# A change to a kernel

A Trainium2 kernel in Tile for eight cores. Each change is traced through the code before it is run; then its result is given, and at the end why.

## The inputs

From the reference program:

~~~python
D_MODEL = 1024
BATCH = 1
SEQ = 512
DEPTH = 2
N_MIXERS = 2
FOURIER_GROUPS = 4
FOURIER_GROUP_DIM = D_MODEL // FOURIER_GROUPS
RET_HEADS = 4
RET_QK_DIM = D_MODEL // RET_HEADS
RET_V_DIM = 2 * RET_QK_DIM
RET_CHUNK = 128
ROPE_BASE = 10000.0
D_FF = -(-8 * D_MODEL // (3 * 256)) * 256
EPS = 1e-6
kernel_name = "hybrid_fourier_retention_adaln_encoder"
_drawn_inputs = setup_float32
def setup_float32(seed: int = 0) -> dict:
    key = jax.random.key(0)
    ks = jax.random.split(key, 14)
    D, F = D_MODEL, D_FF
    n_four = len(range(0, DEPTH, N_MIXERS))
    n_ret = len(range(1, DEPTH, N_MIXERS))
    ret_in_w = 2 * RET_HEADS * RET_QK_DIM + 2 * RET_HEADS * RET_V_DIM
    ret_v_w = RET_HEADS * RET_V_DIM
    nrm = lambda k, shape, s: jax.random.normal(k, shape, jnp.float32) * s
    return {
        "x": nrm(ks[0], (BATCH, SEQ, D), 1.0),
        "c": nrm(ks[1], (BATCH, D), 1.0),
        "w_ada": nrm(ks[2], (DEPTH, D, 6 * D), 0.5 * D ** -0.5),
        "b_ada": nrm(ks[3], (DEPTH, 6 * D), 0.01),
        "norm_mix_g": 1.0 + nrm(ks[4], (DEPTH, D), 0.02),
        "norm_ffn_g": 1.0 + nrm(ks[5], (DEPTH, D), 0.02),
        "w_fourier_out": nrm(ks[6], (n_four, D, D), D ** -0.5),
        "w_ret_in": nrm(ks[7], (n_ret, D, ret_in_w), D ** -0.5),
        "w_ret_out": nrm(ks[8], (n_ret, ret_v_w, D), ret_v_w ** -0.5),
        "w_ffn_in": nrm(ks[9], (DEPTH, D, 2 * F), D ** -0.5),
        "w_ffn_out": nrm(ks[10], (DEPTH, F, D), F ** -0.5),
        "final_norm_g": 1.0 + nrm(ks[11], (D,), 0.02),
        "w_ada_final": nrm(ks[12], (D, 2 * D), 0.5 * D ** -0.5),
        "b_ada_final": nrm(ks[13], (2 * D,), 0.01),
    }
def setup_float32(seed=0):
    import zlib
    import numpy as np
    out = dict(_drawn_inputs(seed))
    spreads = {}
    factors = {'b_ada': 3.445,
     'norm_mix_g': 6.683,
     'norm_ffn_g': 6.915,
     'final_norm_g': 2.977,
     'b_ada_final': 4.284}
    for name, (base, spread) in spreads.items():
        noise = np.random.default_rng([zlib.crc32(name.encode()), seed]).standard_normal(out[name].shape)
        drawn = base * np.exp(spread * noise) if base else spread * noise
        out[name] = __import__('jax').numpy.asarray(drawn.astype(out[name].dtype))
    for name, factor in factors.items():
        out[name] = (out[name] * factor).astype(out[name].dtype)
    return out
def setup_inputs():
    return {k: jnp.asarray(v).astype(jnp.bfloat16) for k, v in setup_float32(0).items()}
~~~

## The kernel

This version passes the check below. Lines that stand in the diff are not repeated here, as marked.

~~~python
from contextlib import ExitStack
import numpy as np
import ml_dtypes
import concourse.bass as bass
from concourse import mybir
from concourse.replica_groups import get_cc_xor_peer_info
BF = mybir.dt.bfloat16
F32 = mybir.dt.float32
I32 = mybir.dt.int32
ACT = mybir.ActivationFunctionType
ALU = mybir.AluOpType
GROUPS = [list(range(8))]
EPS = 1e-6
FT = [(0, 128), (128, 128), (256, 96)]
def input_shard_spec():
    all3 = ("core_a", "core_b", "hbm")
    return {
        "w_ada_final": (None, all3),
        "w_ffn_out": (None, all3, None),
        "w_ret_out": (None, ("core_a", "core_b"), None),
    }
def _tables():
    bf = ml_dtypes.bfloat16
    n = np.arange(256)
    ang = 2 * np.pi * ((n[:, None] * n[None, :]) % 256) / 256
    dft = np.stack([np.cos(ang), -np.sin(ang)], 0) / 16.0
    dft = dft.reshape(2, 2, 128, 256).transpose(2, 0, 1, 3).reshape(128, 1024)
    common = np.concatenate([np.eye(128), dft], 1).astype(bf)
    inv = 10000.0 ** (-np.arange(128) / 128.0)
    lgf = np.log1p(-np.exp2(-5.0 - np.arange(4)))
    lgb = lgf[::-1]
    seq = np.zeros((8, 128, 4, 2, 64))
    dc = np.zeros((8, 128, 32))
    mask = np.zeros((8, 128, 2, 4, 128))
    rope = np.zeros((8, 128, 2, 2, 128))
    j = np.arange(128)
    toks = lambda e, a: 64 * (j // 16) + 32 * a + 16 * e + j % 16
    for c in range(8):
        t = np.arange(512)
        own = 64 * c + np.arange(64)
        th = 2 * np.pi * ((t[:, None] * own[None, :]) % 512) / 512
        s = np.stack([np.cos(th), np.sin(th)], 1) / np.sqrt(512.0)
        seq[c] = s.reshape(4, 128, 2, 64).transpose(1, 0, 2, 3)
        if c == 0:
            dc[c] = np.sqrt(512.0)
        h, e = c // 2, c % 2
        for a in range(2):
            q = toks(e, a)
            for st, (sa, se) in enumerate([(0, e), (0, 1 - e), (1, e), (1, 1 - e)]):
                d = q[None, :] - toks(se, sa)[:, None]
                mask[c, :, a, st] = np.exp(np.abs(d) * np.where(d >= 0, lgf[h], lgb[h])) / 16.0
            rope[c, :, a, 0] = np.cos(q[None] * inv[:, None])
            rope[c, :, a, 1] = np.sin(q[None] * inv[:, None])
    seqt = np.concatenate([seq.reshape(8, 128, 512), dc], 2).astype(bf)
    rett = np.concatenate([mask.reshape(8, 128, 1024), rope.reshape(8, 128, 512)], 2).astype(bf)
    return common, seqt, rett
def kernel(tc, ins, outs):
    nc = tc.nc
    out = outs[0]
    common_np, seq_np, ret_np = _tables()
    common_d = nc.inline_tensor(common_np, name="tab_common")
    seq_d = nc.inline_tensor(seq_np, name="tab_seq")
    ret_d = nc.inline_tensor(ret_np, name="tab_ret")
    pid = nc.sync.partition_id()
    vpid = nc.vector.partition_id()
    hd = pid // 2
    voff = (vpid % 2) * 16
    with tc.sbuf_pool(name="sb", bufs=1) as sb, tc.sbuf_pool(name="xp", bufs=1) as xp, tc.sbuf_pool(
        name="wk", bufs=2
    ) as wk, tc.psum_pool(name="pm", bufs=6) as pmain, tc.psum_pool(name="pq", bufs=2) as psmall, ExitStack() as stack:
        T = lambda name, shape, dt=BF, tag=None: sb.tile(shape, dt, name=name, tag=tag or name)
        W = lambda name, shape, dt=BF, tag=None: wk.tile(shape, dt, name=name, tag=tag or name)
        PM = lambda shape, dt=F32: pmain.tile(shape, dt, name="psm", tag="m")
        PQ = lambda shape, dt=F32: psmall.tile(shape, dt, name="psq", tag="s")
        mm = nc.tensor.matmul
        V, A = nc.vector, nc.scalar
        def load(dst, src, on=None, eng=None):
            d = (eng or nc.sync).dma_start(out=dst, in_=src)
            if on is not None:
                tc.add_manual_dep(
                    d.ins, on.ins.name, mybir.DependencyInfo(mybir.DependencyClass.Sync, mybir.DependencyReason.DATA), reason="load order"
                )
        vec2 = T("vec2", [32, 128])
        load(vec2[0:8, :], ins["c"][0].rearrange("(a p) -> a p", p=128))
        ident_t = T("ident_t", [128, 128])
        load(ident_t[:], common_d[:, 0:128], eng=nc.scalar)
# ... lines 87 to 94 stand in the diff
        xsrc = ins["x"][0].rearrange("(a p) d -> p a d", p=128)
        for k in range(0, 4, 2):
            load(xt[:, k : k + 2, :], xsrc[:, k : k + 2, :])
        vec1 = T("vec1", [128, 128])
        for l in range(2):
            load(vec1[48 * l : 48 * l + 48, :], ins["b_ada"][l].rearrange("(a p) -> a p", p=128), eng=nc.scalar)
        load(vec1[96:112, :], ins["norm_mix_g"].rearrange("l (a p) -> (l a) p", p=128), eng=nc.gpsimd)
        load(vec1[112:128, :], ins["norm_ffn_g"].rearrange("l (a p) -> (l a) p", p=128), eng=nc.gpsimd)
        load(vec2[8:24, :], ins["b_ada_final"].rearrange("(a p) -> a p", p=128), eng=nc.gpsimd)
        load(vec2[24:32, :], ins["final_norm_g"].rearrange("(a p) -> a p", p=128), eng=nc.gpsimd)
        seqt = T("seqt", [128, 544])
# ... lines 106 to 112 stand in the diff
        wfo = T("wfo", [128, 8, 1024])
        wfi, wfx = [], []
        for l in range(2):
            wfi.append(T(f"wfi{l}", [128, 2, 8, 352], tag=("wfi0", "ada0")[l]))
            wfx.append(T(f"wfx{l}", [128, 3, 1024], tag=("wfx0", "wfo")[l]))
        wadaf = T("wadaf", [128, 8, 256], tag="wfx0")
        wq = T("wq", [128, 8, 256])
        wkk = T("wkk", [128, 8, 256])
        wv = T("wv", [128, 8, 512])
        wg = T("wg", [128, 8, 512])
        wro = T("wro", [128, 4, 1024], tag="wfi0")
        rett = T("rett", [128, 1536], tag="dft_t")
        rsrc = ins["w_ret_in"][0].rearrange("(a p) f -> p a f", p=128)
        def load_ffn_in(l, t, on=None):
            src = ins["w_ffn_in"][l].rearrange("(a p) f -> p a f", p=128)
            load(wfi[l][:, t], src[:, :, bass.ds(pid * 352 + 2816 * t, 352)], on)
        def load_ffn_out(l, on=None):
            load(wfx[l][:, 0:2, :], ins["w_ffn_out"][l, 0:256, :].rearrange("(m p) d -> p m d", p=128), on)
            load(wfx[l][0:96, 2, :], ins["w_ffn_out"][l, 256:352, :], on)
        def loads_after(stage, on):
            if stage == "msa":
                src = ins["w_fourier_out"][0].rearrange("(a p) d -> p a d", p=128)
# ... lines 135 to 156 stand in the diff
                load_ffn_in(1, 1, on)
                load_ffn_out(1, on)
        ones = T("ones", [128, 128])
        nc.gpsimd.memset(ones[:], 1.0 / 1024.0)
        ones2 = T("ones2", [128, 128])
        nc.gpsimd.memset(ones2[:], 1.0 / 512.0)
        epsc = T("epsc", [128, 1], F32)
# ... lines 164 to 181 stand in the diff
            view = dst if isinstance(dst, tuple) else (dst, dst[:])
            recv = sem_of[view[0].name]
            inc = cc.remote_dma_broadcast_einops(view[1], src[:], remote_sem=recv, **pat)
            cc.wait_inc(recv, inc, acquire=[view[0][:]])
        def gather(dst, src):
            exchange(dst, src, repeat="R p f -> S p R f")
        def alltoall(dst, src):
            exchange(dst, src, rearrange="R P S F -> S P R F")
        def to_peer(dst, src):
            sem = sem_of[dst.name]
            for arm in tc.SwitchCoreId([mybir.EngineType.Pool], n=512):
                p = get_cc_xor_peer_info(arm.logical, 1, node_id_4=arm.node_id_4)
                cc.remote_dma(
                    dst[:], src[:], remote_sem=sem, pid=p.peer_pid, routing_id=p.peer_routing_id, dma_engine_mask=p.peer_dma_mask
                )
            cc.wait_inc(sem, 16, acquire=[dst[:]])
        stack.enter_context(
            tc.manual_schedule(engines={mybir.EngineType.PE, mybir.EngineType.Activation, mybir.EngineType.DVE})
        )
        def warm(n):
# ... lines 202 to 231 stand in the diff
            tiles = [(w, o) for w in parts for o in range(0, w.shape[2], 128)]
            for m, (w, o) in enumerate(tiles):
                for k in range(8):
                    mm(pr[:, m : m + 1], lhsT=w[:, k, o : o + 128], rhs=csil[:, k : k + 1], start=(k == 0), stop=(k == 7))
            return V.tensor_copy(out=dst[:], in_=pr[:, 0:n])
        def mods(recv, parts):
            s = T("s_" + recv.name, [128, recv.shape[2]], F32)
            i = ada_cols(s, parts)
            gather(recv, s)
            return i
        loads_after("msa", mods(mra[0], [adaA[0]]))
        ss = T("ss", [128, 4], F32)
        for t in range(4):
            if t % 2 == 0:
                junk = W("junk", [128, 1024], tag="ysend")
                A.activation(out=junk[:], in_=xt[:, t, :], func=ACT.Square, accum_out=ss[:, t : t + 1])
            else:
                junk = W("junkv", [128, 1024], tag="ysend")
                V.scalar_tensor_tensor(
                    out=junk[:], in0=xt[:, t, :], scalar=1.0, in1=xt[:, t, :], op0=ALU.mult, op1=ALU.mult, accum_out=ss[:, t : t + 1]
                )
        pv1 = PQ([128, 128], BF)
        nc.tensor.transpose(pv1[:], vec1[:], ident)
        pv2 = PQ([128, 32], BF)
        nc.tensor.transpose(pv2[:], vec2[:], ident[0:32, 0:32])
        px = PM([128, 8, 64], BF)
# ... lines 258 to 265 stand in the diff
        vt1 = T("vt1", [128, 128], F32)
        V.tensor_copy(out=vt1[:], in_=pv1[:])
        vt2 = T("vt2", [128, 32], F32)
        V.tensor_copy(out=vt2[:], in_=pv2[:])
        identf = T("identf", [128, 128], F32)
# ... lines 271 to 277 stand in the diff
            for j in range(4):
                c = 4 * half + j
                for t in range(4):
                    mm(p[:, j, :], lhsT=xt[:, t, 128 * c : 128 * c + 128], rhs=seqr[:, t, :], start=(t == 0), stop=(t == 3))
            pg.append(p)
        mod0 = T("mod0", [128, 48], F32)
        mod1 = T("mod1", [128, 48], F32)
        modf = T("modf", [128, 16], F32)
        def add_bias(dst, recv, bias):
            n = recv.shape[2]
            V.tensor_add(
                out=dst.rearrange("p (r m) -> p r m", m=n), in0=recv, in1=bias.rearrange("p (r m) -> p r m", m=n)
            )
        def gs_of(name, sc, ng):
            g = T(name, [128, 8], F32)
            V.scalar_tensor_tensor(out=g[:], in0=sc, scalar=1.0, in1=ng, op0=ALU.add, op1=ALU.mult)
            return g
        add_bias(mod0[:, 0:16], mra[0][:], vt1[:, 0:16])
        gs_mix0 = gs_of("gs_mix0", mod0[:, 8:16], vt1[:, 96:104])
        shd = T("shd", [128, 8], F32)
        V.tensor_scalar(out=shd[:], in0=mod0[:, 0:8], scalar1=seqt[:, 512:513], scalar2=None, op0=ALU.mult)
        gm = T("gm", [128, 8, 2, 64])
        V.tensor_tensor(
            out=gm[:, 0:4].rearrange("p c s t -> p c (s t)"), in0=pg[0][:],
            in1=gs_mix0[:, 0:4].unsqueeze(2).to_broadcast([128, 4, 128]), op=ALU.mult,
        )
        for j in range(4):
            A.activation(
                out=gm[:, 4 + j].rearrange("p s t -> p (s t)"), in_=pg[1][:, j, :], func=ACT.Copy, scale=gs_mix0[:, 4 + j : 5 + j]
            )
        for e in range(2):
            V.tensor_add(
                out=gm[:, 4 * e : 4 * e + 4, 0, 0:1], in0=gm[:, 4 * e : 4 * e + 4, 0, 0:1], in1=shd[:, 4 * e : 4 * e + 4].unsqueeze(2)
            )
        pf = [PM([128, 4, 64]) for _ in range(2)]
        for g in range(4):
            for m in range(2):
                for i, (kc, s) in enumerate([(0, 0), (0, 1), (1, 0), (1, 1)]):
                    mm(
                        pf[g // 2][:, 2 * (g % 2) + m, :], lhsT=dft[:, s, kc, 128 * m : 128 * m + 128], rhs=gm[:, 2 * g + kc, s, :],
                        start=(i == 0), stop=(i == 3),
                    )
# ... lines 320 to 351 stand in the diff
                self.pn = PQ([128, 32])
                for c in range(8):
# ... lines 354 to 360 stand in the diff
                if self.name == "fin":
                    i = V.tensor_tensor(
                        out=h[:].rearrange("p (j q) t -> p q j t", j=2), in0=t1[:].rearrange("p (q j) t -> p q j t", j=2),
                        in1=self.sh.rearrange("p (q j) -> p q j", j=2).unsqueeze(3).to_broadcast([128, 4, 2, 32]), op=ALU.add,
                    )
                else:
                    i = V.tensor_tensor(out=h[:], in0=t1[:], in1=bc(self.sh), op=ALU.add)
                self.h = h
                return i
            def keep(self):
                if self.src is not xr[self.a]:
                    A.copy(out=xr[self.a][:], in_=self.src[:])
            def send(self, dst):
                i = self.apply()
# ... lines 375 to 381 stand in the diff
                fsend = W("fsend", [128, 256])
                V.tensor_copy(out=fsend[:], in_=pt[:].rearrange("p j f -> p (j f)"))
                gather(fx[self.a], fsend)
        def slots_y(recv):
# ... lines 386 to 428 stand in the diff
                    last = A.activation(out=ysend[:, :, c, :], in_=src, func=ACT.Copy, scale=gate[:, c : c + 1])
# ... lines 430 to 436 stand in the diff
        def mix1():
            add_bias(mod1[:, 0:16], mra[1][:], vt1[:, 48:64])
            g = gs_of("gs_mix1", mod1[:, 8:16], vt1[:, 104:112])
# ... lines 440 to 465 stand in the diff
        vo = [T(f"vo{a}", [128, 512]) for a in range(2)]
        hq = [T(f"hq{a}", [128, 8, 128]) for a in range(2)]
        sgT = [T(f"sgT{a}", [128, 4, 128]) for a in range(2)]
        mask = rett[:, 0:1024].rearrange("p (a j t) -> p a j t", a=2, j=4)
        rope = rett[:, 1024:1536].rearrange("p (a s t) -> p a s t", a=2, s=2)
        def own_tokens(a):
# ... lines 472 to 482 stand in the diff
            V.tensor_tensor(out=t2[:], in0=p[:], in1=rope[:, a, 1, :].unsqueeze(1).to_broadcast([128, 2, 128]), op=ALU.mult)
# ... lines 484 to 490 stand in the diff
            if k0 == 0:
                pv[a] = PM([128, 512])
            for k in range(k0, k1):
                mm(pv[a][:], lhsT=hq[a][:, k, :], rhs=wv[:, k, :], start=(k == 0), stop=(k == 7))
        def store_v(a):
            i = A.copy(out=vo[a][:], in_=pv[a][:])
            to_peer(vp[a], vo[a])
            return i
        def proj_g(a, d0, d1):
            p = PM([128, d1 - d0, 128])
            for d in range(d0, d1):
                for k in range(8):
                    mm(p[:, d - d0, :], lhsT=wg[:, k, 128 * d : 128 * d + 128], rhs=hq[a][:, k, :], start=(k == 0), stop=(k == 7))
            A.activation(out=sgT[a][:, d0:d1, :], in_=p[:], func=ACT.Silu)
        ksrc = [ko[0], kp[0], ko[1], kp[1]]
        vsrc = [vo[0], vp[0], vo[1], vp[1]]
        sc = [T(f"sc{a}", [128, 4, 128]) for a in range(2)]
        z = [T(f"z{a}", [128, 4, 128]) for a in range(2)]
        ysq = [T(f"ysq{a}", [128, 4, 128]) for a in range(2)]
        gr = [T(f"gr{a}", [128, 128], F32) for a in range(2)]
        def scores(a):
            p = PM([128, 4, 128])
            for st in range(4):
                for f in range(2):
# ... lines 515 to 614 stand in the diff
~~~

## The check

Each version is built for the chip and then run in the instruction-level simulator with its race detector on. The run must end, and the outputs must be finite and agree with the reference within bounds. A version can fail by a data race, a semaphore race, a deadlock, NaN or inf, wrong values, a read of memory that it has not written, or a refusal by the build. The simulator fills memory that was never written with NaN and refuses most reads of bytes that still belong to an earlier tile. Tile gives a tile its slot at its first write; tiles of one tag take their slots in the order in which the code first writes them, while other ready work may be reordered; a deadlock over slots is found when the kernel is built.

## Change 1, to the kernel above

~~~diff
--- before.py
+++ after.py
@@ -87,8 +87,10 @@
         ident = ident_t[:]
         ada = [T(f"ada{l}", [128, 6144]) for l in range(2)]
         adaA = [t[:, 0:2048].rearrange("p (k f) -> p k f", k=8) for t in ada]
-        adaB = [ada[0][:, 2048:5120].rearrange("p (k f) -> p k f", k=8), ada[1][:, 2048:6144].rearrange("p (k f) -> p k f", k=8)]
-        adaG = ada[0][:, 5120:6144].rearrange("p (k f) -> p k f", k=8)
+        adaB1 = ada[1][:, 2048:6144].rearrange("p (k f) -> p k f", k=8)
+        adaG1 = ada[0][:, 2048:3072].rearrange("p (k f) -> p k f", k=8)
+        adaS2 = ada[0][:, 3072:5120].rearrange("p (k f) -> p k f", k=8)
+        adaG2 = ada[0][:, 5120:6144].rearrange("p (k f) -> p k f", k=8)
         adasrc = [ins["w_ada"][l].rearrange("(a p) d -> p a d", p=128) for l in range(2)]
         load(adaA[0], adasrc[0][:, :, bass.ds(pid * 256, 256)])
         xt = T("xt", [128, 4, 1024])
@@ -106,7 +108,7 @@
         load(seqt[:], seq_d[bass.ds(pid, 1)].rearrange("o p f -> (o p) f"))
         xown = T("xown", [64, 1024])
         load(xown[:], ins["x"][0, bass.ds(pid * 64, 64), :])
-        load(adaB[0], adasrc[0][:, :, bass.ds(pid * 384 + 2048, 384)])
+        load(adaG1, adasrc[0][:, :, bass.ds(pid * 128 + 2048, 128)])
         dft_t = T("dft_t", [128, 1024])
         load(dft_t[:], common_d[:, 128:1152])
         dft = dft_t[:].rearrange("p (s k f) -> p s k f", s=2, k=2)
@@ -135,22 +137,24 @@
                 for k in range(0, 8, 2):
                     load(wfo[:, k : k + 2, :], src[:, k : k + 2, :], on)
             elif stage == "msb":
-                load(adaG, adasrc[0][:, :, bass.ds(pid * 128 + 5120, 128)], on)
-                for t in range(2):
-                    load_ffn_in(0, t, on)
+                load(adaS2, adasrc[0][:, :, bass.ds(pid * 256 + 3072, 256)], on)
+                load(adaG2, adasrc[0][:, :, bass.ds(pid * 128 + 5120, 128)], on)
+                load_ffn_in(0, 0, on)
+            elif stage == "ms2":
+                load_ffn_in(0, 1, on)
             elif stage == "h0":
                 load_ffn_out(0, on)
                 load(adaA[1], adasrc[1][:, :, bass.ds(pid * 256, 256)], on)
+                load(wv[:], rsrc[:, :, bass.ds(hd * 512 + 2048, 512)], on)
                 load(wkk[:], rsrc[:, :, bass.ds(hd * 256 + 1024, 256)], on)
-                load(wv[:], rsrc[:, :, bass.ds(hd * 512 + 2048, 512)], on)
             elif stage == "y0a":
                 load(wq[:], rsrc[:, :, bass.ds(hd * 256, 256)], on)
                 load(rett[:], ret_d[bass.ds(pid, 1)].rearrange("o p f -> (o p) f"), on)
                 load(wg[:], rsrc[:, :, bass.ds(hd * 512 + 4096, 512)], on)
+                load(adaB1, adasrc[1][:, :, bass.ds(pid * 512 + 2048, 512)], on)
+            elif stage == "y0b":
+                load(wadaf[:], ins["w_ada_final"].rearrange("(a p) d -> p a d", p=128), on)
                 load(wro[:], ins["w_ret_out"][0].rearrange("(a p) d -> p a d", p=128), on)
-            elif stage == "y0b":
-                load(adaB[1], adasrc[1][:, :, bass.ds(pid * 512 + 2048, 512)], on)
-                load(wadaf[:], ins["w_ada_final"].rearrange("(a p) d -> p a d", p=128), on)
             elif stage == "hr":
                 load_ffn_in(1, 0, on)
             elif stage == "kv":
@@ -164,18 +168,18 @@
         nc.gpsimd.memset(epsc[:], EPS)
         warm_t = T("warm_t", [128, 512])
         nc.gpsimd.memset(warm_t[:], 0.0)
-        scr = T("scr", [128, 1], F32)
         X = lambda name, shape, dt=BF: xp.tile(shape, dt, name=name)
         mra = [X(f"mra{l}", [128, 8, 2], F32) for l in range(2)]
-        mrb = [X("mrb0", [128, 8, 3], F32), X("mrb1", [128, 8, 6], F32)]
-        mrg = X("mrg", [128, 8, 1], F32)
+        mrg = [X(f"mrg{i}", [128, 8, 1], F32) for i in range(2)]
+        mrs = X("mrs", [128, 8, 2], F32)
+        mrb1 = X("mrb1", [128, 8, 6], F32)
         hx = {n: [X(f"{n}{a}", [128, 8, 8, 32]) for a in range(2)] for n in ("h0_", "hr_", "hf_")}
         yx = {n: [X(f"{n}{a}", [128, 8, 256]) for a in range(2)] for n in ("y0_", "y1_")}
         rr = [X(f"rr{a}", [128, 8, 128]) for a in range(2)]
         kp = [X(f"kp{a}", [128, 256]) for a in range(2)]
         vp = [X(f"vp{a}", [128, 512]) for a in range(2)]
         fx = [X(f"fin{a}", [128, 8, 256]) for a in range(2)]
-        dsts = mra + mrb + [mrg] + sum(hx.values(), []) + sum(yx.values(), []) + rr + kp + vp + fx
+        dsts = mra + mrg + [mrs, mrb1] + sum(hx.values(), []) + sum(yx.values(), []) + rr + kp + vp + fx
         cc = stack.enter_context(tc.collective(replica_groups=GROUPS, shared_outs=[d[:] for d in dsts], sems=len(dsts)))
         sem_of = {d.name: s for d, s in zip(dsts, cc.sems)}
         def exchange(dst, src, **pat):
@@ -202,30 +206,18 @@
             p = PM([128, 256])
             for _ in range(n):
                 mm(p[:], lhsT=warm_t[:, 0:128], rhs=warm_t[:, 0:256], start=True, stop=True)
-        def act_table(func):
-            A.activation(out=scr[:], in_=epsc[:], func=func)
-        def newton(x):
-            n = x.shape[1]
-            y = W(f"rsy{n}", [128, n], F32)
-            t = W(f"rst{n}", [128, n], F32)
-            V.tensor_scalar(out=y[:].bitcast(I32), in0=x[:].bitcast(I32), scalar1=-0.5, scalar2=1597463007.0, op0=ALU.mult, op1=ALU.add)
-            for i in range(2):
-                dst = y if i == 0 else x
-                V.tensor_tensor(out=t[:], in0=y[:], in1=y[:], op=ALU.mult)
-                V.scalar_tensor_tensor(out=t[:], in0=t[:], scalar=-0.5, in1=x[:], op0=ALU.mult, op1=ALU.mult)
-                V.scalar_tensor_tensor(out=dst[:], in0=t[:], scalar=1.5, in1=y[:], op0=ALU.add, op1=ALU.mult)
-        def rsqrt(x, pn, on_act):
-            if on_act:
-                A.activation(out=x[:], in_=pn[:], func=ACT.Sqrt, bias=epsc[:, 0:1])
-                V.reciprocal(out=x[:], in_=x[:])
-            else:
-                V.tensor_scalar(out=x[:], in0=pn[:], scalar1=EPS, scalar2=None, op0=ALU.add)
-                newton(x)
+        def table_log():
+            A.preload_act_table_set("natural_log_exp_and_others")
+        def table_silu():
+            A.preload_act_table_set("silu_and_others")
+        def rsqrt(x, v, scale=1.0):
+            A.activation(out=x[:], in_=v[:], func=ACT.Ln, scale=scale, bias=epsc[:, 0:1])
+            A.activation(out=x[:], in_=x[:], func=ACT.Exp, scale=-0.5)
         pc = PQ([128, 8], BF)
         nc.tensor.transpose(pc[:], vec2[0:8, :], ident[0:8, 0:8])
         csil = T("csil", [128, 8])
         A.activation(out=csil[:], in_=pc[:], func=ACT.Silu)
-        act_table(ACT.Sqrt)
+        table_log()
         def ada_cols(dst, parts):
             n = dst.shape[1]
             pr = PQ([128, 8])
@@ -258,8 +250,7 @@
         for c in range(8):
             nc.tensor.transpose(px[:, c, :], xown[:, 128 * c : 128 * c + 128], ident[0:64, 0:64])
         rs = T("rs", [128, 4], F32)
-        V.tensor_scalar(out=rs[:], in0=ss[:], scalar1=1.0 / 1024.0, scalar2=EPS, op0=ALU.mult, op1=ALU.add)
-        newton(rs)
+        rsqrt(rs, ss, 1.0 / 1024.0)
         seqr = T("seqr", [128, 4, 128])
         for t in range(4):
             V.tensor_scalar(out=seqr[:, t, :], in0=seqt[:, 128 * t : 128 * t + 128], scalar1=rs[:, t : t + 1], scalar2=None, op0=ALU.mult)
@@ -271,7 +262,7 @@
         A.copy(out=identf[:], in_=ident)
         xT = T("xT", [128, 8, 64], F32)
         A.copy(out=xT[:], in_=px[:])
-        loads_after("msb", mods(mrb[0], [adaB[0]]))
+        loads_after("msb", mods(mrg[0], [adaG1]))
         pg = []
         for half in range(2):
             p = PM([128, 4, 128])
@@ -320,32 +311,35 @@
         fT = T("fT", [128, 8, 64])
         V.tensor_copy(out=fT[:, 0:4], in_=pf[0][:])
         A.copy(out=fT[:, 4:8], in_=pf[1][:])
-        add_bias(mod0[:, 16:40], mrb[0][:], vt1[:, 16:40])
-        gs_ffn0 = gs_of("gs_ffn0", mod0[:, 32:40], vt1[:, 112:120])
+        add_bias(mod0[:, 16:24], mrg[0][:], vt1[:, 16:24])
         pm = PM([128, 8, 64])
         mm(pm[:].rearrange("p c t -> p (c t)"), lhsT=warm_t[:, 0:128], rhs=warm_t[:], start=True, stop=False)
         for k in range(8):
             for c in range(8):
                 mm(pm[:, c, :], lhsT=wfo[:, k, 128 * c : 128 * c + 128], rhs=fT[:, k, :], start=False, stop=(k == 7 and c == 7))
         xr = [T("xr0", [128, 8, 32], F32), T("xr1", [128, 8, 32], F32)]
+        loads_after("ms2", mods(mrs, [adaS2]))
         bc = lambda v: v.unsqueeze(2).to_broadcast([128, 8, 32])
         class Norm:
-            def __init__(self, a, gs, sh, name, on_act):
-                self.a, self.gs, self.sh, self.name, self.on_act = a, gs, sh, name, on_act
+            def __init__(self, a, gs, sh, name):
+                self.a, self.gs, self.sh, self.name = a, gs, sh, name
                 self.src = xr[a]
-            def reduce(self, slots, acc):
-                p = PQ([128, 8, 32])
-                if acc:
-                    mm(p[:].rearrange("p c t -> p (c t)"), lhsT=identf[:], rhs=xr[self.a][:].rearrange("p c t -> p (c t)"), start=True, stop=False)
+            def begin(self):
+                self.p = PQ([128, 8, 32])
+                flat = lambda t: t[:].rearrange("p c t -> p (c t)")
+                mm(flat(self.p), lhsT=identf[:], rhs=flat(xr[self.a]), start=True, stop=False)
+                self.src = self.p
+            def reduce(self, slots):
+                fresh = self.src is xr[self.a]
+                p = PQ([128, 8, 32]) if fresh else self.p
                 for i, (dst, s) in enumerate(slots(p)):
-                    mm(dst, lhsT=ident, rhs=s, start=(i == 0 and not acc), stop=(i == 7))
-                if acc:
-                    self.src = p
-                else:
+                    mm(dst, lhsT=ident, rhs=s, start=(i == 0 and fresh), stop=(i == 7))
+                if fresh:
                     V.tensor_add(out=xr[self.a][:], in0=p[:], in1=xr[self.a][:])
             def square(self):
                 self.sq = W("sq", [128, 8, 32])
                 A.activation(out=self.sq[:], in_=self.src[:], func=ACT.Square)
+            def scale(self):
                 self.t1 = W("t1", [128, 8, 32], F32)
                 V.tensor_tensor(out=self.t1[:], in0=self.src[:], in1=bc(self.gs), op=ALU.mult)
             def mean(self):
@@ -354,7 +348,7 @@
                     mm(self.pn[:], lhsT=ones[:], rhs=self.sq[:, c, :], start=(c == 0), stop=(c == 7))
             def rstd(self):
                 self.r = W("rstd", [128, 32], F32)
-                rsqrt(self.r, self.pn, self.on_act)
+                rsqrt(self.r, self.pn)
             def apply(self):
                 t1, h = self.t1, W(self.name, [128, 8, 32])
                 V.tensor_tensor(out=t1[:], in0=t1[:], in1=self.r[:].unsqueeze(1).to_broadcast([128, 8, 32]), op=ALU.mult)
@@ -375,7 +369,6 @@
                 gather((dst, dst[:].rearrange("p r c t -> p r (c t)")), self.h[:].rearrange("p c t -> p (c t)"))
                 return i
             def send_out(self):
-                self.apply()
                 pt = PQ([128, 2, 128], BF)
                 for j in range(2):
                     nc.tensor.transpose(pt[:, j, :], self.h[:, 4 * j : 4 * j + 4, :].rearrange("p q t -> p (q t)"), ident)
@@ -386,43 +379,55 @@
             return lambda p: [(p[:].rearrange("p c t -> p (c t)"), recv[:, r, :]) for r in range(8)]
         def slots_r(recv):
             return lambda p: [(p[:, :, 16 * e : 16 * e + 16], recv[:, 2 * h + e, :]) for e in range(2) for h in range(4)]
-        nh0 = [Norm(a, gs_ffn0[:], mod0[:, 24:32], "hsend", True) for a in range(2)]
+        gs_ffn0 = T("gs_ffn0", [128, 8], F32)
+        nh0 = [Norm(a, gs_ffn0[:], mod0[:, 24:32], "hsend") for a in range(2)]
         for a in range(2):
             tmp = W("tmpm", [128, 8, 32], F32)
             V.tensor_tensor(out=tmp[:], in0=pm[:, :, 32 * a : 32 * a + 32], in1=bc(mod0[:, 16:24]), op=ALU.mult)
             V.tensor_add(out=xr[a][:], in0=tmp[:], in1=xT[:, :, 32 * a : 32 * a + 32])
             nh0[a].square()
             nh0[a].mean()
-        for a in range(2):
             nh0[a].rstd()
-            last = nh0[a].send(hx["h0_"][a])
-        loads_after("h0", last)
-        act_table(ACT.Silu)
-        mods(mrg, [adaG])
-        add_bias(mod0[:, 40:48], mrg[:], vt1[:, 40:48])
-        warm(12)
+            if a == 0:
+                add_bias(mod0[:, 24:40], mrs[:], vt1[:, 24:40])
+                V.scalar_tensor_tensor(out=gs_ffn0[:], in0=mod0[:, 32:40], scalar=1.0, in1=vt1[:, 112:120], op0=ALU.add, op1=ALU.mult)
+                nh0[a].scale()
+                nh0[a].send(hx["h0_"][a])
+        mods(mrg[1], [adaG2])
+        nh0[1].scale()
+        loads_after("h0", nh0[1].send(hx["h0_"][1]))
+        table_silu()
+        add_bias(mod0[:, 40:48], mrg[1][:], vt1[:, 40:48])
+        warm(14)
         def ffn_half(l, a, h, gate, evac, hooks):
             hook = lambda key: [f() for f in hooks.get(key, [])]
             act = W("act", [128, 3, 256])
+            sg = W("sg", [128, 3, 256])
+            def tile_in(t, m):
+                o, n = FT[m]
+                p = PM([128, 256])
+                for k in range(8):
+                    mm(p[0:n, :], lhsT=wfi[l][:, t, k, o : o + n], rhs=h[:, :, k, :], start=(k == 0), stop=(k == 7))
+                return p[0:n, :]
             for m, (o, n) in enumerate(FT):
-                ps = []
-                for t in range(2):
-                    p = PM([128, 256])
-                    for k in range(8):
-                        mm(p[0:n, :], lhsT=wfi[l][:, t, k, o : o + n], rhs=h[:, :, k, :], start=(k == 0), stop=(k == 7))
-                    ps.append(p)
-                    if t == 0:
-                        sg = W("sg", [128, 256])
-                        A.activation(out=sg[0:n, :], in_=p[0:n, :], func=ACT.Silu)
-                        hook(f"F{m}g")
-                V.tensor_tensor(out=act[0:n, m, :], in0=ps[1][0:n, :], in1=sg[0:n, :], op=ALU.mult)
-                hook(f"F{m}")
+                A.activation(out=sg[0:n, m, :], in_=tile_in(0, m), func=ACT.Silu)
+                hook(f"G{m}")
+            for m, (o, n) in enumerate(FT):
+                V.tensor_tensor(out=act[0:n, m, :], in0=tile_in(1, m), in1=sg[0:n, m, :], op=ALU.mult)
+                hook(f"U{m}")
             ysend = W("ysend", [128, 8, 8, 32])
+            pos = {}
+            def tile_out(c, ms):
+                if c not in pos:
+                    pos[c] = PM([128, 256])
+                for m in ms:
+                    n = FT[m][1]
+                    mm(pos[c][:], lhsT=wfx[l][0:n, m, 128 * c : 128 * c + 128], rhs=act[0:n, m, :], start=(m == 0), stop=(m == 2))
+            for c in range(3):
+                tile_out(c, (0, 1))
             for c in range(8):
-                po = PM([128, 256])
-                for m, (o, n) in enumerate(FT):
-                    mm(po[:], lhsT=wfx[l][0:n, m, 128 * c : 128 * c + 128], rhs=act[0:n, m, :], start=(m == 0), stop=(m == 2))
-                src = po[:].rearrange("p (s t) -> p s t", s=8)
+                tile_out(c, (2,) if c < 3 else (0, 1, 2))
+                src = pos[c][:].rearrange("p (s t) -> p s t", s=8)
                 if evac[c] == "V":
                     last = V.tensor_scalar(out=ysend[:, :, c, :], in0=src, scalar1=gate[:, c : c + 1], scalar2=None, op0=ALU.mult)
                 else:
@@ -430,7 +435,7 @@
                 hook(f"O{c}")
             alltoall(yx[("y0_", "y1_")[l]][a], ysend[:].rearrange("p s c t -> p s (c t)"))
             return last
-        nr = [Norm(a, None, mod1[:, 0:8], "hsend", a == 1) for a in range(2)]
+        nr = [Norm(a, None, mod1[:, 0:8], "hsend") for a in range(2)]
         h0 = hx["h0_"]
         last = ffn_half(0, 0, h0[0], mod0[:, 40:48], "VAVAVAVA", {"O0": [lambda: mods(mra[1], [adaA[1]])]})
         loads_after("y0a", last)
@@ -440,26 +445,30 @@
             for n in nr:
                 n.gs = g[:]
         wvs = T("wvs", [128, 8], F32)
-        def center_sum(k):
-            junk = W("junkw", [128, 512], tag="t1")
-            A.activation(out=junk[:], in_=wv[:, k, :], func=ACT.Copy, accum_out=wvs[:, k : k + 1])
+        def center_sum(*ks):
+            for k in ks:
+                junk = W("junkw", [128, 512], tag="rsend")
+                if k % 2 == 0:
+                    A.activation(out=junk[:], in_=wv[:, k, :], func=ACT.Copy, accum_out=wvs[:, k : k + 1])
+                else:
+                    V.scalar_tensor_tensor(
+                        out=junk[:], in0=wv[:, k, :], scalar=0.0, in1=wv[:, k, :], op0=ALU.mult, op1=ALU.add, accum_out=wvs[:, k : k + 1]
+                    )
         def center():
             V.tensor_scalar(out=wvs[:], in0=wvs[:], scalar1=1.0 / 512.0, scalar2=None, op0=ALU.mult)
             for k in range(8):
                 V.tensor_scalar(out=wv[:, k, :], in0=wv[:, k, :], scalar1=wvs[:, k : k + 1], scalar2=None, op0=ALU.subtract)
-        cs = lambda *ks: [lambda k=k: center_sum(k) for k in ks]
         hooks = {
-            "F1": [mix1, lambda: nr[0].reduce(slots_y(yx["y0_"][0]), False), nr[0].square],
-            "F2g": [nr[0].mean],
-            "F2": [lambda: act_table(ACT.Sqrt), nr[0].rstd, lambda: nr[0].send(hx["hr_"][0])],
-            "O1": cs(0), "O2": cs(1), "O3": cs(2),
+            "G0": [lambda: center_sum(0, 1, 3)],
+            "G1": [lambda: center_sum(2, 5, 7)],
+            "G2": [mix1, table_log, lambda: nr[0].reduce(slots_y(yx["y0_"][0])), nr[0].square, nr[0].scale],
+            "U0": [nr[0].mean, nr[0].rstd],
+            "U1": [lambda: nr[0].send(hx["hr_"][0]), lambda: center_sum(4, 6)],
+            "O0": [center],
         }
         last = ffn_half(0, 1, h0[1], mod0[:, 40:48], "AAAAAVAV", hooks)
         loads_after("y0b", last)
-        for k in range(3, 8):
-            center_sum(k)
-        center()
-        warm(8)
+        nr[1].begin()
         hr = hx["hr_"]
         ko = [T(f"ko{a}", [128, 256]) for a in range(2)]
         qT = [T(f"qT{a}", [128, 2, 128]) for a in range(2)]
@@ -472,11 +481,13 @@
             V.tensor_copy(
                 out=hq[a][:].rearrange("p c (r t) -> p c r t", r=8), in_=hr[a][:, :, :, bass.ds(voff, 16)].rearrange("p r c t -> p c r t")
             )
-        def proj_rope(a, w, dst):
+        def proj(a, w):
             p = PM([128, 2, 128])
             for f in range(2):
                 for k in range(8):
                     mm(p[:, f, :], lhsT=w[:, k, 128 * f : 128 * f + 128], rhs=hq[a][:, k, :], start=(k == 0), stop=(k == 7))
+            return p
+        def rotate(a, p, dst):
             t1 = W("rt1", [128, 2, 128])
             t2 = W("rt2", [128, 2, 128])
             V.tensor_tensor(out=t1[:], in0=p[:], in1=rope[:, a, 0, :].unsqueeze(1).to_broadcast([128, 2, 128]), op=ALU.mult)
@@ -484,7 +495,7 @@
             V.tensor_sub(out=dst[:, 0, :], in0=t1[:, 0, :], in1=t2[:, 1, :])
             V.tensor_add(out=dst[:, 1, :], in0=t2[:, 0, :], in1=t1[:, 1, :])
         def proj_k(a):
-            proj_rope(a, wkk, ko[a][:].rearrange("p (f t) -> p f t", f=2))
+            rotate(a, proj(a, wkk), ko[a][:].rearrange("p (f t) -> p f t", f=2))
             to_peer(kp[a], ko[a])
         pv = [None, None]
         def proj_v(a, k0, k1):
@@ -515,100 +526,109 @@
                     mm(p[:, st, :], lhsT=ksrc[st][:, 128 * f : 128 * f + 128], rhs=qT[a][:, f, :], start=(f == 0), stop=(f == 1))
             V.tensor_tensor(out=sc[a][:], in0=p[:], in1=mask[:, a], op=ALU.mult)
         def attend(a):
-            p = PM([128, 4, 128])
-            for d in range(4):
-                for st in range(4):
-                    mm(p[:, d, :], lhsT=vsrc[st][:, 128 * d : 128 * d + 128], rhs=sc[a][:, st, :], start=(st == 0), stop=(st == 3))
-            V.tensor_tensor(out=z[a][:], in0=p[:], in1=sgT[a][:], op=ALU.mult)
-            A.activation(out=ysq[a][:], in_=p[:], func=ACT.Square)
+            for e in range(2):
+                p = PM([128, 2, 128])
+                for j in range(2):
+                    d = 2 * e + j
+                    for st in range(4):
+                        mm(p[:, j, :], lhsT=vsrc[st][:, 128 * d : 128 * d + 128], rhs=sc[a][:, st, :], start=(st == 0), stop=(st == 3))
+                V.tensor_tensor(out=z[a][:, 2 * e : 2 * e + 2, :], in0=p[:], in1=sgT[a][:, 2 * e : 2 * e + 2, :], op=ALU.mult)
+                A.activation(out=ysq[a][:, 2 * e : 2 * e + 2, :], in_=p[:], func=ACT.Square)
         def group_var(a):
             pvar = PQ([128, 128])
             for d in range(4):
                 mm(pvar[:], lhsT=ones2[:], rhs=ysq[a][:, d, :], start=(d == 0), stop=(d == 3))
-            rsqrt(gr[a], pvar, True)
-        def ret_out(a):
+            rsqrt(gr[a], pvar)
+        def ret_out(a, hooks):
             rsend = W("rsend", [128, 8, 8, 16])
-            for c in range(8):
-                if c % 4 == 0:
-                    po = PM([128, 4, 128])
-                for d in range(4):
-                    mm(po[:, c % 4, :], lhsT=wro[:, d, 128 * c : 128 * c + 128], rhs=z[a][:, d, :], start=(d == 0), stop=(d == 3))
-                if c % 4 == 3:
-                    for j in range(4):
-                        cj = c - 3 + j
-                        V.scalar_tensor_tensor(
-                            out=rsend[:, :, cj, :], in0=po[:, j, :].rearrange("p (s t) -> p s t", s=8), scalar=mod1[:, 16 + cj : 17 + cj],
-                            in1=gr[a][:].rearrange("p (s t) -> p s t", s=8), op0=ALU.mult, op1=ALU.mult,
-                        )
+            for c in range(0, 8, 2):
+                po = PM([128, 2, 128])
+                for j in range(2):
+                    for d in range(4):
+                        o = 128 * (c + j)
+                        mm(po[:, j, :], lhsT=wro[:, d, o : o + 128], rhs=z[a][:, d, :], start=(d == 0), stop=(d == 3))
+                for j in range(2):
+                    V.scalar_tensor_tensor(
+                        out=rsend[:, :, c + j, :], in0=po[:, j, :].rearrange("p (s t) -> p s t", s=8), scalar=mod1[:, 16 + c + j : 17 + c + j],
+                        in1=gr[a][:].rearrange("p (s t) -> p s t", s=8), op0=ALU.mult, op1=ALU.mult,
+                    )
+                for f in hooks.get(c, []):
+                    f()
             alltoall(rr[a], rsend[:].rearrange("p s c t -> p s (c t)"))
-        qd = lambda a: qT[a][:]
         own_tokens(0)
         proj_k(0)
-        nr[1].reduce(slots_y(yx["y0_"][1]), True)
+        pq = proj(0, wq)
+        nr[1].reduce(slots_y(yx["y0_"][1]))
         nr[1].square()
-        proj_v(0, 0, 4)
+        nr[1].scale()
+        rotate(0, pq, qT[0])
+        proj_v(0, 0, 3)
         nr[1].mean()
         nr[1].rstd()
-        proj_v(0, 4, 8)
+        proj_v(0, 3, 8)
         last = nr[1].send(hr[1])
         loads_after("hr", last)
-        act_table(ACT.Silu)
         nr[1].keep()
+        table_silu()
         store_v(0)
-        proj_rope(0, wq, qd(0))
         proj_g(0, 0, 4)
-        mods(mrb[1], [adaB[1], wadaf[:]])
-        add_bias(mod1[:, 16:48], mrb[1][:, :, 0:4], vt1[:, 64:96])
-        add_bias(modf[:], mrb[1][:, :, 4:6], vt2[:, 8:24])
-        gs_ffn1 = gs_of("gs_ffn1", mod1[:, 32:40], vt1[:, 120:128])
-        gs_fin = gs_of("gs_fin", modf[:, 8:16], vt2[:, 24:32])
+        mods(mrb1, [adaB1, wadaf[:]])
         own_tokens(1)
         proj_k(1)
         proj_v(1, 0, 8)
         last = store_v(1)
         loads_after("kv", last)
-        proj_rope(1, wq, qd(1))
+        proj_g(1, 0, 2)
         scores(0)
-        proj_g(1, 0, 2)
+        proj_g(1, 2, 4)
+        table_log()
         attend(0)
-        proj_g(1, 2, 4)
-        act_table(ACT.Sqrt)
+        add_bias(mod1[:, 16:48], mrb1[:, :, 0:4], vt1[:, 64:96])
+        rotate(1, proj(1, wq), qT[1])
         group_var(0)
-        ret_out(0)
+        ret_out(0, {})
+        add_bias(modf[:], mrb1[:, :, 4:6], vt2[:, 8:24])
+        gs_ffn1 = gs_of("gs_ffn1", mod1[:, 32:40], vt1[:, 120:128])
+        gs_fin = gs_of("gs_fin", modf[:, 8:16], vt2[:, 24:32])
+        nf = [Norm(a, gs_ffn1[:], mod1[:, 24:32], "hsend") for a in range(2)]
+        nf[0].begin()
         scores(1)
         attend(1)
+        nf[0].reduce(slots_r(rr[0]))
+        nf[0].square()
+        nf[0].scale()
         group_var(1)
-        ret_out(1)
-        nf = [Norm(a, gs_ffn1[:], mod1[:, 24:32], "hsend", True) for a in range(2)]
-        for a in range(2):
-            nf[a].reduce(slots_r(rr[a]), True)
-            nf[a].square()
-            nf[a].mean()
-            nf[a].rstd()
-            nf[a].keep()
-            nf[a].send(hx["hf_"][a])
-            if a == 0:
-                warm(10)
-        act_table(ACT.Silu)
-        fin = [Norm(a, gs_fin[:], modf[:, 0:8], "fin", a == 1) for a in range(2)]
+        ret_out(1, {0: [nf[0].mean, nf[0].rstd], 2: [lambda: nf[0].send(hx["hf_"][0]), nf[0].keep, table_silu]})
+        nf[1].begin()
+        warm(10)
+        fin = [Norm(a, gs_fin[:], modf[:, 0:8], "fin") for a in range(2)]
         hf = hx["hf_"]
-        ffn_half(1, 0, hf[0], mod1[:, 40:48], "VAVAVAVA", {})
+        hooks = {
+            "G2": [table_log, lambda: nf[1].reduce(slots_r(rr[1])), nf[1].square, nf[1].scale],
+            "U0": [nf[1].mean, nf[1].rstd, table_silu, nf[1].keep],
+            "U1": [lambda: nf[1].send(hx["hf_"][1])],
+        }
+        ffn_half(1, 0, hf[0], mod1[:, 40:48], "VAVAVAVA", hooks)
         dst_rows = out[0].rearrange("(r a t) (q f) -> a q t r f", r=8, a=2, t=32, q=4)
         def store_rows(a):
             for q in range(4):
-                eng = nc.sync if q % 2 == 0 else nc.gpsimd
+                eng = nc.sync if q % 2 == 0 else nc.scalar
                 eng.dma_start(out=dst_rows[a, q], in_=fx[a][32 * q : 32 * q + 32, :, :])
         hooks = {
-            "F1": [lambda: fin[0].reduce(slots_y(yx["y1_"][0]), False), fin[0].square],
-            "F2g": [fin[0].mean],
-            "F2": [lambda: act_table(ACT.Sqrt), fin[0].rstd],
-            "O5": [fin[0].send_out],
+            "G2": [table_log, lambda: fin[0].reduce(slots_y(yx["y1_"][0])), fin[0].square, fin[0].scale],
+            "U0": [fin[0].mean, fin[0].rstd],
+            "U1": [fin[0].apply],
         }
         ffn_half(1, 1, hf[1], mod1[:, 40:48], "AAAAAVAV", hooks)
-        store_rows(0)
-        fin[1].reduce(slots_y(yx["y1_"][1]), True)
+        fin[1].begin()
+        fin[0].send_out()
+        warm(10)
+        fin[1].reduce(slots_y(yx["y1_"][1]))
         fin[1].square()
+        fin[1].scale()
         fin[1].mean()
         fin[1].rstd()
+        fin[1].apply()
         fin[1].send_out()
+        store_rows(0)
         store_rows(1)
~~~

### Trace

**Step 1. The hunks.**
- Views of `ada`: `adaB1` is ada1 2048:6144; `adaG1`, `adaS2`, `adaG2` are ada0 2048:3072, 3072:5120, 5120:6144.
- Early load: `adaG1` replaces `adaB[0]`.
- Stages: new "ms2"; wv before wkk; `adaB1` moves to "y0a", `wro` to "y0b".
- Receive tiles: `mrg0`, `mrg1`, `mrs`, `mrb1`; `scr` goes.
- Newton goes; `rsqrt` is Ln then Exp, with table preloads.
- `Norm`: `begin` opens a PSUM group early (tag "s", 2 slots); `scale` is split off.
- `ffn_half`: gates first, `sg` becomes [128,3,256], outputs 0..2 start early.
- `center_sum`: junk in tag "rsend", odd k on the Vector engine.
- `proj`/`rotate` split, `attend` in halves, `ret_out` in pairs, new tail order, stores on `nc.scalar`.

**Step 2. Do the ada columns match their readers?** Core r loads 128 columns at `pid * 128 + 2048`, so `mrg[0]` [128,8,1] fills `mod0[:, 16:24]`. `adaS2` has 256 columns per core from 3072, n=2, filling `mod0[:, 24:40]`. `adaG2` from 5120 fills 40:48. `mrb1` has 4 tiles from `adaB1` and 2 from `wadaf`, 6 in all, split 0:4 and 4:6. View widths 1024/8=128, 2048/8=256 and 4096/8=512 equal the load widths.

**Step 3. Are the loads placed ahead of their readers?** `mods(mrs, [adaS2])` reads what "msb" loaded; `ms2` then loads up-half `wfi0`. `gs_ffn0` is created before `nh0` and written in the a=0 trip, before `nh0[0].scale()`; a=1 scales after the loop. `wadaf` takes tag "wfx0" and `wro` takes "wfi0"; both are issued at "y0b", whose `on` is the last evacuation of the second half. Their slots free once that half's matmuls finish, and nothing in that half needs them.

**Step 4. Can the two "s" slots lock up?** `nr[1].begin()` holds one until `nr[1].keep()`. Between them only `mean` takes another (`pn`), released by Ln. `mods(mrb1)` comes after `keep`. `nf[0].begin()` holds one; `pvar` of `group_var(1)` takes the other and is read by Ln before hook 0 of `ret_out` makes `pn`. `nf[0].keep` runs at hook 2, before `nf[1].begin()`. In the last half `fin[0].reduce` uses p, then pn; `fin[1].begin()` holds one slot while `fin[0].send_out()` uses `pt`, then `pn`, then `pt` again. Two are enough each time.

**Step 5. Do the open groups keep their sums?** `begin` has `start=True, stop=False`; `reduce` then uses `start=(i == 0 and fresh)`, False. The Trainium skill's PSUM page says a first matmul clears bits only in its own bank, and other live tiles occupy other banks. `pos[0..2]` likewise start at m=0 and end at m=2 in their own tiles; with the last up tile that is four of six "m" slots.

**Step 6. Are all eight sums present before `center`?** G0: 0, 1, 3; G1: 2, 5, 7; U1: 4, 6. `center` is hook O0, after U1. The odd form gives wv·0 + wv = wv, with an fp32 accumulator. `proj_v(0, 0, 3)` comes later.

**Step 7. Are names and cross-core waits in order?** `mix1` sets `n.gs` before `nr[0].scale`; `nr[1].scale` is later. `fin[a].apply` writes `h` before `send_out`. `rr[0]` is sent before `nf[0].reduce`, `rr[1]` before the G2 hook of `ffn_half(1, 0)`, and `y1_[0]` before `fin[0].reduce`. Each wait is met by a send earlier in the same program on every core. `scale` has one PSUM input and one SBUF input, and ACT may read PSUM for Ln.

**Step 8. Does SBUF still hold everything?** `sg` grows from 512 to 1536 bytes in two slots (+2048); the Newton tiles go (2·(32+32+128+128)=640, with 32-byte rounding), as does `scr` (32), and one more `s_` tile comes (+32). Net growth is 1408 bytes. The printed kernel and diff together show every allocation, so the total can be formed, in bytes per partition.

Pool `sb`, large tags:
- ada0+ada1 24576; xt 8192; seqt 1088; xown 2048; dft_t/rett 3072; wfo 16384; wfi0 11264; wfx0 6144; wq, wkk, wv, wg 24576. Sum 97344.

Pool `sb`, the rest:
- vec2, ident_t, vec1, ones, ones2 1280; epsc, warm_t, csil 1088; six `s_` and ss 224; vt1, vt2, identf 1152; rs, seqr 1056; xT 2048; mods 448; gs_mix0, shd, gm 2112; fT 1024; xr 2048; four gs and wvs 160 (gs_mix0 apart: gs_mix1, gs_ffn0, gs_ffn1, gs_fin); ko, qT, vo, hq 8192; sgT, sc, z, ysq 8192; gr 1024. Sum 30048.

So `sb` is 127392.

Pool `xp`: hx 24576, yx 16384, rr 4096, kp 1024, vp 2048, fx 8192, small receives 448. Sum 56768.

Pool `wk`, one slot: ysend 4096, tmpm 1024, sq 512, t1 1024, rstd 128, hsend 512, fin 512, fsend 512, sg 1536, act 1536, rsend 2048, rt1 512, rt2 512. Sum 14464, twice 28928.

Total 213088.

**Step 9. Against what limit?** The Trainium skill's SBUF page gives 224 KiB active less a 16 KiB descriptor scratch, about 208 KiB: 229376 − 16384 = 212992. The new total is 96 bytes over. The old total is 213088 − 1408 = 211680, which fits with 1312 to spare, consistent with a passing build. The excess depends on rounding small tiles to 32 bytes: unrounded, epsc, csil, ss, rs and the `s_` tiles save 28+16+16+16+136=212, leaving 116 bytes free. Tile does pad SBUF tiles to 32 bytes per partition, so the rounded figure stands. The limit is stated only as approximate.

**Step 10. Weighing.** No ordering, slot or arithmetic fault was found; steps 2 to 7 close on printed lines. What remains is space: three pools open together ask for slightly more than the usable partition, chiefly through `sg = W("sg", [128, 3, 256])`. That would be met before any run, on every schedule. The margin is tiny, so a pass stays quite possible; the forecast is a refusal by the build for lack of space.

Verdict before the run: the build refuses it (chance of passing: 45 in 100).

### Result

The version was refused by the build.

~~~text
ValueError: Not enough space for pool "wk" with 28.25 kb per partition, max_allocated=0 in MemoryType.SB. There was 28 kb per partition left
Pool allocated at kernel.py:80
~~~

## Trying a fix

Steps 8 to 10 found this fault. The message's 28.25 kb is step 8's 28928 bytes for pool "wk", swollen by `sg = W("sg", [128, 3, 256])`; 28 kb was left. At least 0.25 kb must go, and `fsend` can reuse idle "hsend" slots.

~~~diff
--- before.py
+++ after.py
@@ -373,5 +373,5 @@
                 for j in range(2):
                     nc.tensor.transpose(pt[:, j, :], self.h[:, 4 * j : 4 * j + 4, :].rearrange("p q t -> p (q t)"), ident)
-                fsend = W("fsend", [128, 256])
+                fsend = W("fsend", [128, 256], tag="hsend")
                 V.tensor_copy(out=fsend[:], in_=pt[:].rearrange("p j f -> p (j f)"))
                 gather(fx[self.a], fsend)
~~~

Dropping the own tag of `fsend` removes two slots of 512 bytes, so "wk" asks for 27904 bytes, 27.25 kb, against 28 kb. Both tiles are bf16 and 512 bytes wide. Every "hsend" tile is written and sent before the first `send_out`, so the order of writes closes no cycle; each `fsend` only waits for an `hf_` send to be read. The remaining risk is a schedule or race fault hidden by the refusal. Chance of passing: 83 in 100.

The patched version passed the check.

The pass confirms that returning 1024 bytes to "wk" removes the refusal and that the schedule it hid passes the check; the patched version was not run on a chip. The patch cures the fault for the check and keeps the whole change. It gives up the two slots of `fsend`'s own, so each `fsend` waits for an `hf_` send to finish reading. Sharing the tag "fin" would free as many bytes (not run).

## Why change 1 failed

The deciding rule comes from the message: a pool must fit in what the other open pools leave. In `wk` every tag counts `bufs=2` times, so the wider `sg` costs 2048 bytes, and removing the Newton tiles returns only 640. Before the change "wk" needed 27520 bytes, and the printed `sb` and `xp` tiles have the same sum in both versions, so the small `sg` protected the kernel by 1152 bytes.

On a chip. The build refuses this version, so no program exists and nothing reaches a chip.

The trace in hindsight. The forecast was right. Steps 8 and 9 decided it: the "wk" sum is exactly the figure of the message, and `sg` was named as the chief growth.

Step 9 is false in "The new total is 96 bytes over": the message's figures give 256. Its "1312 to spare" for the old kernel then becomes 28672 − 27520 = 1152. The printed tiles recount to 184160 bytes for `sb` and `xp`, which under a limit of 212992 would leave 28832, not 28672; no printed line accounts for the 160 bytes.

Step 9 is also false in "The excess depends on rounding small tiles to 32 bytes": the 212 bytes it counts as saved do not cover 256, so "leaving 116 bytes free" falls with it. Step 7's "`scale` has one PSUM input and one SBUF input" is false where no `begin` opened the group: for `nh0`, `nr[0]` and `fin[0]`, `self.src` is `xr[self.a]`, so both inputs are in SBUF. That is allowed as well and has no part in the refusal.

To carry over. When a change widens a tile in a pool with several slots and SBUF is nearly full, add every tag in bytes times its slots, subtract only the tags that really go, and treat a computed margin of a few hundred bytes as undecided, because the limit used in such a sum is only approximate.
